# A change to a kernel

A Trainium2 kernel in raw Bass. Each change is traced through the code before it is run; then its result is given, and at the end why.

## The inputs

From the reference program:

~~~python
D_MODEL = 1024
BATCH = 1
SEQ = 256
DEPTH = 2
D_MIX = D_MODEL
MLA_HEADS = 8
NOPE_DIM = 64
ROPE_DIM = 32
V_DIM = 64
QK_DIM = NOPE_DIM + ROPE_DIM
Q_RANK = 256
KV_RANK = 128
MLA_WIDTH = MLA_HEADS * V_DIM
LRU_WIDTH = D_MIX - MLA_WIDTH
LRU_BLOCKS = 8
LRU_BLOCK = LRU_WIDTH // LRU_BLOCKS
CONV_WIDTH = 4
LRU_C = 8.0
IN_SPLITS = (Q_RANK, Q_RANK + KV_RANK, Q_RANK + KV_RANK + ROPE_DIM,
             Q_RANK + KV_RANK + ROPE_DIM + LRU_WIDTH)
IN_COLS = Q_RANK + KV_RANK + ROPE_DIM + 2 * LRU_WIDTH
D_FF = 2816
N_EXPERTS = 8
TOP_K = 2
D_FF_EXPERT = 3584
N_DENSE = (DEPTH + 1) // 2
N_MOE = DEPTH // 2
ROPE_THETA = 10000.0
Q_BLOCK = 128
EPS = 1e-6
kernel_name = "hymba_mla_rglru_moe_adaln_trunk"
~~~

The reference program's inputs, by name, type and shape:

~~~text
x: float32 [1, 256, 1024]
c: float32 [1, 1024]
positions: int32 [1, 256]
w_ada: float32 [2, 2, 1024, 3072]
b_ada: float32 [2, 2, 3072]
norm_gain: float32 [2, 2, 1024]
w_in: float32 [2, 1024, 1440]
latent_gain: float32 [2, 384]
w_q_up: float32 [2, 256, 768]
w_kv_up: float32 [2, 128, 1024]
q_gain: float32 [2, 96]
k_gain: float32 [2, 96]
conv_w: float32 [2, 4, 512]
conv_b: float32 [2, 512]
w_a: float32 [2, 8, 64, 64]
b_a: float32 [2, 512]
w_x: float32 [2, 8, 64, 64]
b_x: float32 [2, 512]
lru_lambda: float32 [2, 512]
out_gain: float32 [2, 1024]
w_out: float32 [2, 1024, 1024]
ffn_w_gate: float32 [1, 1024, 2816]
ffn_w_up: float32 [1, 1024, 2816]
ffn_w_down: float32 [1, 2816, 1024]
router_w: float32 [1, 1024, 8]
moe_w_gate: float32 [1, 8, 1024, 3584]
moe_w_up: float32 [1, 8, 1024, 3584]
moe_w_down: float32 [1, 8, 3584, 1024]
~~~

## The kernel

This version passes the check below. Parts that the changes do not touch are left out, as marked.

~~~python
from contextlib import ExitStack
import numpy as np
import concourse.bass as bass
from concourse import mybir
from concourse.alu_op_type import AluOpType as ALU
F32 = mybir.dt.float32
F32R = mybir.dt.float32r
I32 = mybir.dt.int32
U32 = mybir.dt.uint32
ACT = mybir.ActivationFunctionType
AX = mybir.AxisListType.X
P = 128
EPS = 1e-6
NEG = -1e30
GELU_A = 0.044715
GELU_B = float(np.sqrt(2.0 / np.pi))
FT = 2
EFT = 4
SLOTS = 7
SPLITS = 3
TWO_PI = 2.0 * np.pi
def cody_waite():
    c1 = 6.28125
    c2 = float(np.round((TWO_PI - c1) * 2.0 ** 21) / 2.0 ** 21)
    return c1, c2, float(np.float32(TWO_PI - c1 - c2))
def trunk(nc, x_in, c_in, pos_in, w_ada, b_ada, norm_gain, w_in, latent_gain, w_q_up, w_kv_up, q_gain, k_gain,
          conv_w, conv_b, w_a, b_a, w_x, b_x, lru_lambda, out_gain, w_out, ffn_gate, ffn_up, ffn_down,
          router_w, moe_gate, moe_up, moe_down, out):
    _, SEQ, D = x_in.shape
    DEPTH = w_ada.shape[0]
    IN_COLS = w_in.shape[2]
    Q_RANK = w_q_up.shape[1]
    KV_RANK = w_kv_up.shape[1]
    LRU = conv_w.shape[2]
    TAPS = conv_w.shape[1]
    QK = q_gain.shape[1]
    NOPE = 64
    ROPE = QK - NOPE
    HALF = ROPE // 2
    H = w_q_up.shape[2] // QK
    V = w_kv_up.shape[2] // H - NOPE
    RAW = Q_RANK + KV_RANK
    D_FF = ffn_gate.shape[2]
    NE = router_w.shape[2]
    D_FFE = moe_gate.shape[3]
    LAT = Q_RANK + KV_RANK + ROPE
    NT = SEQ // P
    KD = D // P
    LT = LRU // P
    FW = FT * P
    CHUNKS = D_FF // FW
    EW = EFT * P
    ECHUNKS = D_FFE // EW
    SCALE = float(QK) ** -0.5
# ... lines 55 to 57 left out
    with ExitStack() as ctx:
        def sb(name, cols, dt=F32):
            return ctx.enter_context(nc.sbuf_tensor(name, [P, cols], dt))
        def two_views(name, cols):
            with nc.sbuf_tensor(f"{name}_r", [P, cols], F32R) as rounded:
                pass
            return sb(name, cols), rounded
        sems = {}
        def sem(name):
            if name not in sems:
                sems[name] = ctx.enter_context(nc.semaphore(name))
            return sems[name]
        ps = ctx.enter_context(nc.psum_tensor("ps", [P, 8, 512], F32))
        PIECE = KD * EW
        HALFP = PIECE // 2
        arena = sb("arena", SLOTS * PIECE)
        CELL = 3 * D
        CELLS = SLOTS * PIECE // CELL
# ... lines 76 to 79 left out
        F, Fr = two_views("F", 3724)
        ident = sb("ident", P)
        identr = ctx.enter_context(nc.sbuf_tensor("identr", [P, P], F32R))
# ... lines 83 to 91 left out
        cact = sb("cact", KD)
# ... lines 93 to 95 left out
        rs = sb("rs", 48)
        mx = sb("mx", 2 * H)
        den = sb("den", 2 * H)
        mark = sb("mark", 16)
        posm = sb("posm", NT * NE)[:, :].rearrange("p (t e) -> p t e", t=NT)
        wts = sb("wts", NT * NE)[:, :].rearrange("p (t e) -> p t e", t=NT)
# ... lines 102 to 105 left out
        tokens, tokensr = two_views("tokens", 3 * D)
        def part(buf, at, *dims):
            n = int(np.prod(dims))
            v = buf[:, at:at + n]
            if len(dims) == 1:
                return v
            names = "abcd"[:len(dims)]
            return v.rearrange(f"p ({' '.join(names)}) -> p {' '.join(names)}",
                               **{k: d for k, d in zip(names[1:], dims[1:])})
# ... lines 115 to 132 left out
        PT = part(work, 5632, NT + 1, H, P)
# ... lines 134 to 157 left out
        fl = part(Fr, 2 * FT * SEQ, 2, FT * SEQ)
        hTh = part(tokensr, 0, KD, P)
        hTl = part(tokensr, KD * P, KD, P)
        fTs = part(tokensr, 2 * KD * P, 2, EFT * P)
        hnat = part(F, 0, NT, D)
        e_tg = part(F, 2048, EW)
        e_hid = part(F, 2560, EW)
        fTs_last = part(Fr, 2048, 2, EFT * P)
        sel = part(F, 3072, NT, P)
        swT = part(F, 3328, NT * P)
        rowbuf = part(work, 12800, 512)
        cpad = part(work, 17728, KD, 63)
        pick = part(work, 18232, 8)
        gacc = lq.rearrange("p i n -> p (i n)")
        ynat = hT[:, 0:KD // 2, :].rearrange("p k n -> p (k n)")
        gate_cols = part(tokens, 0, KD, P)
        gate_row = hT[:, KD // 2:KD, :].rearrange("p k n -> p (k n)")
        pos_i = sb("pos_i", NT, I32)
        pos_f = sb("pos_f", NT)
        ivf = part(work, 2 * P, HALF)
# ... lines 178 to 180 left out
        SPLIT0, TOKENS = CELLS, CELLS + 2 * SPLITS * HALFP // CELL
        def place(cell, cols):
            if cell < CELLS:
                return arena[:, cell * CELL:cell * CELL + cols]
            if cell < TOKENS:
                return split[:, (cell - SPLIT0) * CELL:(cell - SPLIT0) * CELL + cols]
            return tokens[:, 0:cols]
# ... lines 188 to 192 left out
        fills = [("ada", 0, k, c, []) for k, c in enumerate(SS0)]
# ... lines 194 to 202 left out
        GATE = (((0, 1, 1, 2 * D), (1, 1, 2, 2 * D), (2, 1, TOKENS, 2 * D), (3, 3, 5, 0), (6, 2, 6, 0)),
                ((0, 3, 1, 0), (3, 3, 2, 0), (6, 2, 0, 0)))
        STEPS = [("gate", 0, k) for k in range(KD)] + [("ada", 1, k) for k in range(KD)]
# ... lines 206 to 241 left out
        NP = len(pieces)
        HP = 2 * NP
# ... lines 244 to 256 left out
        def fill_sem(cell):
            return sem("small_in" if cell is None else f"place{cell}_in")
        def late_sem(cell):
            return sem(f"late{cell}_in")
        def wait_fill(eng, kind, a, i):
            cell, value = landed[kind, a, i]
            eng.wait_ge(late_sem(cell) if (kind, a) == ("ada", 2) else fill_sem(cell), value)
            return cell
        def ada_cols(a):
            return 2 * D if a < 2 else 3 * D
        def gate_home(a):
            return place(0, CELL)[:, 2 * D:] if a == 0 else place(11, CELL)[:, 2 * D:]
        def gate_piece(a, i):
            k0, n, cell, at = GATE[a][i]
            return (part(place(cell, CELL)[:, at:at + n * D], 0, n, D),
                    w_ada[0, a, k0 * P:(k0 + n) * P, 2 * D:].rearrange("(k p) n -> p k n", p=P))
        def unit(kind, c):
            at = (WORK0 + 2 * (c % 3)) * CELL + "gud".index(kind) * HALFP
            return arena[:, at:at + HALFP]
        TABLE = 2 * NE + 1
        COUNT = 2 * TABLE
        def fT_parts(c):
            both = fTs_last if c == ECHUNKS - 1 else fTs
            return both[:, 0, :], both[:, 1, :]
        def piece_slot(i):
            return i % SLOTS
        def piece_half(j):
            j = j % HP
            at = piece_slot(j // 2) * PIECE + (j % 2) * HALFP
            return arena[:, at:at + HALFP]
        def bank2(b, n=2):
            return ps[:, b:b + n, :].rearrange("p b n -> p (b n)")
        up_done = {c: 2 * pieces.index(("u", c)) + 1 for c in range(ECHUNKS)}
        turn_after = {up_done[c] + (2 if c < ECHUNKS - 1 else 1): c for c in range(ECHUNKS)}
        GATHER_AFTER = up_done[ECHUNKS - 1]
        SWT_AFTER = SPLIT_H_AFTER = GATHER_AFTER + 2
# ... lines 293 to 297 left out
        def _(sp):
            sp.dma_start(x[:, :, :], x_in[0].rearrange("(t p) d -> p t d", p=P)).then_inc(sem("x_in"), 16)
            def piece(i, e):
                kind, c = pieces[i]
                at = piece_slot(i) * PIECE
                es = bass.ds(e, 1)
                if kind == "d":
                    src = moe_down[0, es, c * EW:(c + 1) * EW, :].rearrange("e (f p) n -> p (e f) n", p=P)
                    dst = part(arena, at, EFT, D)
                else:
                    w = moe_gate if kind == "g" else moe_up
                    src = w[0, es, :, c * EW:(c + 1) * EW].rearrange("e (k p) f -> p (e k) f", p=P)
                    dst = part(arena, at, KD, EW)
                sp.dma_start(dst, src).then_inc(sem(f"piece{piece_slot(i)}_in"), 16)
# ... lines 312 to 353 left out
            def rest(p, e, n0, n1):
                for i in range(n0, n1):
                    n = i + (pieces[min(i + 1, NP - 1)] == ("d", 0))
                    if pieces[i] != ("d", 0):
                        sp.wait_ge(sem("w_lo"), p * HP + 2 * (n - SLOTS) + 2)
                    piece(i, e)
# ... lines 360 to 362 left out
            AHEAD = (SPLITS + 1) // 2
# ... lines 364 to 373 left out
        def _(pool):
            g = nc.gpsimd
            g.memset(ident[:, :], 0.0).then_inc(sem("g0"), 1)
            g.memset(ones[:, :], 1.0).then_inc(sem("g0"), 1)
            g.memset(zero[:, :], 0.0).then_inc(sem("g0"), 1)
# ... lines 379 to 393 left out
            for l in range(DEPTH):
# ... lines 395 to 405 left out
                pool.wait_ge(sem("pad"), l + 1)
                g.memset(mark[:, 0:1], 0.0).then_inc(sem("wbd_zero"), 1)
                if l == 0:
                    for kind, a, k, cell, waits in late:
                        for name, value in waits:
                            pool.wait_ge(sem(name), value)
                        if kind == "gate":
                            dst, src = gate_piece(a, k)
                            g.dma_start(dst, src).then_inc(sem("late_gate_in"), 16)
                            continue
                        g.dma_start(place(cell, 3 * D), w_ada[a // 2, a % 2, k * P:(k + 1) * P, :])\
                            .then_inc(late_sem(cell), 16)
            pool.wait_ge(sem("hnat_ps"), 1)
            g.memset(swT, 0.0).then_inc(sem("no_outputs"), 1)
            g.memset(ynat, 0.0).then_inc(sem("no_outputs"), 1)
            pool.wait_ge(sem("no_outputs"), 2)
            g.memset(mark[:, 3:4], 0.0).then_inc(sem("y_sb"), 1)
        @block.tensor
        def _(pe):
            mm = nc.tensor.matmul
            tr = nc.tensor.transpose
            def ada_rows(k):
                w = place(wait_fill(pe, "ada", 0, k), 2 * D)
                for r in range(4):
                    last = mm(ps[32 * r:32 * r + 32, 7, :], cpad[:, k, 31 - r:63 - r], w[:, 512 * r:512 * r + 512],
                              start=k == 0, stop=k == KD - 1, skip_group_check=True)
                last.then_inc(sem("ada_row"), 1)
            def row_columns(rows, bank):
                for i in range(4):
                    last = mm(ps[:, bank, 8 * i:8 * i + 8], rows[:, i * P:(i + 1) * P], pick, start=True, stop=True)
                return last
            def ada_reduce(acc, n, bank, last_step):
                pe.wait_ge(sem("ada_step"), last_step)
                for j in range(n):
                    last = mm(ps[:, bank, j:j + 96], acc[:, j * P:(j + 1) * P], ones[:, 0:96],
                              start=True, stop=True)
                last.then_inc(sem("ada_red"), 1)
            def norm_transposes(n, meanwhile=None):
                b0 = 4 * (n % 2)
                for t in range(NT):
                    pe.wait_ge(sem("xn"), 2 * n + t + 1)
                    for j in range(KD):
                        last = tr(ps[:, b0 + j // 2, (j % 2) * SEQ + t * P:(j % 2) * SEQ + (t + 1) * P],
                                  xn[:, t, j * P:(j + 1) * P], ident[:, :])
                    if t == 0 and meanwhile:
                        meanwhile()
                last.then_inc(sem("xT_ps"), 1)
            def gate_row_sums(acc, bank):
                for half in range(2):
                    last = mm(ps[:, bank + half, :], ones[:, :], acc[:, 512 * half:512 * half + 512], start=True, stop=True)
                last.then_inc(sem("grow_ps"), 1)
            def h_ready(n):
                pe.wait_ge(sem("hT_act"), n + 1)
                pe.wait_ge(sem("hT_dve"), n + 1)
            def residual_transposes(n):
                pe.wait_ge(sem("yg"), 1)
                for t in range(NT):
                    for j in range(KD):
                        last = tr(ps[:, 2 * t + j // 4, (j % 4) * P:(j % 4 + 1) * P], ygT[:, j, t * P:(t + 1) * P],
                                  ident[:, :])
                last.then_inc(sem("res_ps"), 1)
# ... lines 467 to 479 left out
                def win(k, a, b):
                    return parts[k // 2][:, k % 2, a:b]
                def latents(t, k):
                    return mm(ps[:, 4 + t, 0:LAT], hT[:, k, t * P:(t + 1) * P], win(k, 0, LAT),
                              start=(k == 0), stop=(k == KD - 1), skip_group_check=True)
                def recurrent(which, k):
                    b0 = (6, 0)[which]
                    for i in range(LT):
                        c0 = LAT + which * LRU + i * P
                        last = mm(ps[:, b0 + i // 2, (i % 2) * SEQ:(i % 2 + 1) * SEQ], win(k, c0, c0 + P),
                                  hT[:, k, :], start=(k == 0 and i % 2 == 0), stop=(k == KD - 1),
                                  skip_group_check=True)
                    return last
# ... lines 493 to 535 left out
                def turn_qk(t):
                    bq, bk = ((4, 2), (6, 0))[t]
                    pe.wait_ge(sem("qk"), 2 * l + t + 1)
                    pe.wait_ge(sem("v"), 2 * l + t + 1)
                    for src, b0 in ((qn, bq), (kn, bk)):
                        for h in range(H):
                            last = tr(ps[0:QK, b0 + h // 4, (h % 4) * P:(h % 4 + 1) * P], src[:, t, h, :], ident[:, :])
                        last.then_inc(sem("qkT_ps"), 1)
                def gates(g):
                    for i in range(LT):
                        last = mm(ps[:, 2 + i // 2, (i % 2) * SEQ:(i % 2 + 1) * SEQ], wbd[:, g, i, :], lx[:, i, :],
                                  start=True, stop=True)
                    last.then_inc(sem("rg_ps"), 1)
# ... lines 549 to 611 left out
                def project(t, half, k0, bank):
                    for k in range(k0, k0 + LT):
                        last = mm(ps[:, bank, :], mT[:, k, t * P:(t + 1) * P],
                                  parts[k // 3][:, k % 3, half * 512:(half + 1) * 512], start=(k == k0),
                                  stop=(k == k0 + LT - 1))
                    last.then_inc(sem("wout_done"), 1)
# ... lines 618 to 636 left out
                def triple(out_, w, xh, xl, first, last_):
                    h, lo = (s[:, w[0], w[1]:w[1] + P] for s in (wh, wl))
                    mm(out_, h, xh, start=first, stop=False, skip_group_check=True)
                    mm(out_, h, xl, start=False, stop=False, skip_group_check=True)
                    return mm(out_, lo, xh, start=False, stop=last_, skip_group_check=True)
# ... lines 642 to 668 left out
            def experts():
                def behind_first_tile():
                    for i in range(SPLITS):
                        mm(ps[:, 0, 0:1], ident[:, :], zero[:, 0:1], start=True, stop=True).then_inc(sem("w_used"), 1)
                    ada_reduce(place(TOKENS, 3 * D), 3 * KD, 1, step["ada", 3, KD - 1])
                norm_transposes(3, behind_first_tile)
# ... lines 675 to 700 left out
                pe.wait_ge(sem("meta"), 1)
                pe.wait_ge(sem("gate_row"), 1)
                gather(0)
                weights(0)
                passes = pe.value_load(meta[0:1, COUNT:COUNT + 1], min_val=NE, max_val=2 * NE)
                with pe.Fori(0, passes) as p:
                    one_pass(p)
                last_spread(passes)
            def gather(p):
                pe.wait_ge(sem("sel"), 2 * p + 1)
                for k in range(KD):
                    for t in range(NT):
                        last = mm(ps[:, 2 + k // 4, (k % 4) * P:(k % 4 + 1) * P], hnat[:, t, k * P:(k + 1) * P],
                                  sel[:, t, :], start=(t == 0), stop=(t == NT - 1))
                    if k % 4 == 3:
                        last.then_inc(sem("gath_ps"), 1)
            def weights(p):
                pe.wait_ge(sem("sel"), 2 * p + 2)
                for t in range(NT):
                    last = tr(ps[:, 7, t * P:(t + 1) * P], sel[:, t, :], ident[:, :])
                last.then_inc(sem("swT_ps"), 1)
            def spread(p, t):
                pe.wait_ge(sem("y_sb"), p + 1)
                if t == 0:
                    pe.wait_ge(sem("hT_lo"), 2 * p + 2)
                pe.wait_ge(sem("x_add"), 2 * p + t + 1)
                for half in range(2):
                    last = mm(ps[:, 2 + half, :], swT[:, t * P:(t + 1) * P], ynat[:, half * 512:(half + 1) * 512],
                              start=True, stop=True)
                last.then_inc(sem("spread_ps"), 1)
            def last_spread(p):
                pe.wait_ge(sem("y_sb"), p + 1)
                pe.wait_ge(sem("hT_lo"), 2 * p + 2)
                pe.wait_ge(sem("x_add"), 2 * p + 1)
                for t in range(NT):
                    for half in range(2):
                        mm(ps[:, 2 - 2 * t + half, :], swT[:, t * P:(t + 1) * P],
                           ynat[:, half * 512:(half + 1) * 512], start=True, stop=True)\
                            .then_inc(sem("last_ps"), 1)
            def one_pass(p):
                def triple(out_, xh, xl, at, n, first, last_):
                    b, c0 = at
                    h, lo = wh[:, b, c0:c0 + n], wl[:, b, c0:c0 + n]
                    mm(out_, xh, h, start=first, stop=False, skip_group_check=True)
                    mm(out_, xh, lo, start=False, stop=False, skip_group_check=True)
                    return mm(out_, xl, h, start=False, stop=last_, skip_group_check=True)
                for j in range(HP):
                    kind, c = pieces[j // 2]
                    half = j % 2
                    if kind == "g" and c == 0:
                        pe.wait_ge(sem("hT_lo"), 2 * p + half + 1)
                    if kind == "g" and c == 1 and half == 0:
                        pe.wait_ge(sem("x_add"), 2 * p + 3)
                    if kind == "d" and half == 0:
                        pe.wait_ge(sem("fT_lo"), p * ECHUNKS + c + 1)
                    pe.wait_ge(sem("w_lo"), p * HP + j + 1)
                    if kind == "d":
                        for f in range(EFT // 2):
                            ff = half * EFT // 2 + f
                            for n in range(2):
                                last = triple(ps[:, 4 + n, :], *(x_[:, ff * P:(ff + 1) * P] for x_ in fT_parts(c)),
                                              (j % SPLITS, f * D + n * 512), 512, c == 0 and ff == 0,
                                              c == ECHUNKS - 1 and ff == EFT - 1)
                    else:
                        for k in range(KD // 2):
                            kk = half * KD // 2 + k
                            last = triple(ps[:, 2 * (c % 2) + (kind == "u"), :], hTh[:, kk, :], hTl[:, kk, :],
                                          (j % SPLITS, k * EW), EW, kk == 0, kk == KD - 1)
                    last.then_inc(sem("w_used"), 1)
                    if j in (0, 2):
                        spread(p, j // 2)
                    if j == GATHER_AFTER:
                        gather(p + 1)
                    if j in turn_after:
                        c = turn_after[j]
                        pe.wait_ge(sem("e_hid"), p * ECHUNKS + c + 1)
                        if c == 1:
                            pe.wait_ge(sem("swT"), p + 1)
                        for f in range(EFT):
                            last = tr(ps[:, 6 + c % 2, f * P:(f + 1) * P], e_hid[:, f * P:(f + 1) * P], ident[:, :])
                        last.then_inc(sem("fT_ps"), 1)
                    if j == SWT_AFTER:
                        weights(p + 1)
# ... lines 784 to 786 left out
            tr(ps[0:QK, 0, 224:228], rowsC[0:4, :], ident[0:4, 0:4])
            tr(ps[:, 0, P:P + 96], rowsB[0:96, :], ident[0:96, 0:96]).then_inc(sem("cols_ps"), 1)
            pe.wait_ge(sem("cols_in"), 1)
            for l in range(DEPTH):
# ... lines 791 to 796 left out
        def _(act):
            A = nc.scalar.activation
# ... lines 799 to 817 left out
            act.wait_ge(sem("cols_in"), 1)
            A(cact[:, :], colA[:, C0:C0 + KD], ACT.Tanh, scale=0.5).then_inc(sem("a_set"), 1)
            A(m2ls[:, :], colA[:, LM:LM + 8], ACT.Abs).then_inc(sem("a_set"), 1)
            act.wait_ge(sem("a_set"), 2)
# ... lines 822 to 824 left out
            act.wait_ge(sem("consts"), 3)
            A(identr[:, :], ident[:, :], ACT.Copy).then_inc(sem("a_set"), 1)
            A(maskr, mask, ACT.Copy).then_inc(sem("a_set"), 1)
            roots = [0]
            def root(n, at=0):
                roots[0] += 1
                act.wait_ge(sem("ms"), roots[0])
                A(rs[:, at:at + n], st[:, at:at + n], ACT.Sqrt).then_inc(sem("root"), 1)
            def norm(n, meanwhile=None):
                if n == 0:
# ... lines 835 to 840 left out
                if n == 0:
                    act.wait_ge(sem("ada_row"), KD)
                    A(rowbuf, ps[:, 7, :], ACT.Copy).then_inc(sem("row_sb"), 1)
                if meanwhile:
                    meanwhile()
# ... lines 846 to 852 left out
            def gate_evac(n):
                act.wait_ge(sem("gate_ok"), 2)
                for j in range(KD // 2):
                    last = A(ygT[:, j, :], ps[:, 4 + j // 2, (j % 2) * SEQ:(j % 2 + 1) * SEQ], ACT.Copy,
                             scale=adav[:, n, 16 + j:17 + j])
                last.then_inc(sem("yg_a"), 1)
            def mixer(l):
# ... lines 860 to 868 left out
                act.wait_ge(sem("rec_ps"), 2 * l + 1)
                A(xp[:, :, TAPS - 1:], bank2(6).rearrange("p (i n) -> p i n", i=LT), ACT.Copy).then_inc(sem("xp"), 1)
                act.wait_ge(sem("xp"), l + 1)
                for i in range(LT):
# ... lines 873 to 875 left out
                act.wait_ge(sem("rec_ps"), 2 * l + 2)
                A(gr, bank2(0).rearrange("p (i n) -> p i n", i=LT), ACT.Copy).then_inc(sem("rec_sb"), 1)
                act.wait_ge(sem("rec_sb"), l + 1)
                A(lq, gr, ACT.Square).then_inc(sem("g_sq"), 1)
                def squares(t):
# ... lines 881 to 890 left out
                    A(v_sb[:, t, :].rearrange("p (h n) -> p h n", h=H), kv[:, :, NOPE:NOPE + V], ACT.Copy,
                      scale=rs[:, 33 + 3 * t:34 + 3 * t]).then_inc(sem("v"), 1)
                def turned_q(t, bq):
                    act.wait_ge(sem("qkT_ps"), 4 * l + 2 * t + 1)
                    A(qT[0:QK, :, t * P:(t + 1) * P], ps[0:QK, bq:bq + 2, :].rearrange("p b (h n) -> p (b h) n", h=4),
                      ACT.Copy, scale=gainc[0:QK, 4 + l:5 + l]).then_inc(sem("qT"), 1)
                squares(0)
                root(24)
# ... lines 899 to 907 left out
                def gate_tanh(g, dst):
                    act.wait_ge(sem("rg_ps"), 2 * l + g + 1)
                    for i in range(LT):
                        last = A(dst[:, i, :], ps[:, 2 + i // 2, (i % 2) * SEQ:(i % 2 + 1) * SEQ], ACT.Tanh,
                                 bias=hb[:, g * 8 + l * LT + i:g * 8 + l * LT + i + 1], scale=0.5)
                    last.then_inc(sem("rg"), 1)
                def exps(n, buf, b0, keys, at, heads):
                    act.wait_ge(sem("nmax"), 3 * l + n + 1)
                    per = 512 // keys
                    for h in heads:
                        src = ps[:, b0 + (h - heads[0]) // per, (h % per) * keys:(h % per + 1) * keys]
                        last = A(buf[:, h, :], src, ACT.Exp, bias=mx[:, at + h:at + h + 1], scale=SCALE,
                                 accum_out=den[:, at + h:at + h + 1])
                    last.then_inc(sem("p"), 1)
# ... lines 922 to 933 left out
                act.wait_ge(sem("pT_ps"), 3 * l + 1)
                A(PT[:, 0, :, :].rearrange("p h n -> p (h n)"), bank2(4), ACT.Copy).then_inc(sem("pT_a"), 1)
                exps(1, s1, 6, SEQ, 0, list(range(0, 4)))
                exps(2, s1, 0, SEQ, 0, list(range(4, 8)))
                act.wait_ge(sem("pT_ps"), 3 * l + 3)
                A(PT[:, 1, 4:8, :].rearrange("p h n -> p (h n)"), ps[:, 6, :], ACT.Copy).then_inc(sem("pT_a"), 1)
                act.wait_ge(sem("lq_free"), l + 1)
                act.wait_ge(sem("lt"), 2 * l + 2)
# ... lines 942 to 958 left out
            def dense():
                def high(n):
                    kind, c = units[n]
                    act.wait_ge(sem(f"ffn_{kind}{c % 3}_in"), 16 * (c // 3 + 1))
                    if n >= SPLITS:
                        act.wait_ge(sem("f_wused"), n - SPLITS + 1)
                    A(wh[:, n % SPLITS, :], unit(kind, c), ACT.Copy).then_inc(sem("f_hi"), 1)
                norm(1, lambda: high(0))
                for half, ready in enumerate(("hT_act", "hT_dve")):
# ... lines 968 to 972 left out
                for n, (kind, c) in enumerate(units):
                    if kind == "u":
                        act.wait_ge(sem("f_wused"), n + 1)
                        A(f_tg, ps[:, 2 * (c % 2), :], ACT.Tanh, scale=0.5).then_inc(sem("f_tanh"), 1)
                        act.wait_ge(sem("f_hid"), c + 1)
                        A(fh[:, c % 2, :], f_hid, ACT.Copy).then_inc(sem("fh"), 1)
                    if n + SPLITS < len(units):
                        high(n + SPLITS)
                act.wait_ge(sem("f_wused"), len(units))
                gate_evac(1)
            def experts():
                norm(3, lambda: [high(0, j) for j in range(SPLITS)])
                act.wait_ge(sem("hnat_ps"), 1)
                A(hnat[:, 0, :], bank2(0), ACT.Copy).then_inc(sem("hnat"), 1)
                act.wait_ge(sem("w_dif"), 1)
                A(st[:, 8:10], st[:, 8:10], ACT.Exp).then_inc(sem("w_exp"), 1)
                act.wait_ge(sem("gate_ps"), 1)
                A(gate_row, bank2(6), ACT.Copy).then_inc(sem("gate_row"), 1)
                act.wait_ge(sem("meta"), 1)
                passes = act.value_load(meta[0:1, COUNT:COUNT + 1], min_val=NE, max_val=2 * NE)
# ... lines 993 to 995 left out
            def high(p, j):
                i = j // 2
                n = NP // SLOTS * p + i // SLOTS + 1
                act.wait_ge(sem(f"piece{piece_slot(i)}_in"), 16 * n)
                act.wait_ge(sem("w_used"), p * HP + j + 1)
                A(wh[:, j % SPLITS, :], piece_half(j), ACT.Copy).then_inc(sem("w_hi"), 1)
            def high_h(p):
                for half in range(2):
                    act.wait_ge(sem("gath_ps"), 2 * p + half + 1)
                    A(hTh[:, half * 4:half * 4 + 4, :].rearrange("p k n -> p (k n)"), ps[:, 2 + half, :], ACT.Copy)\
                        .then_inc(sem("hT_hi"), 1)
            def one_pass(p):
                for j in range(HP):
                    if j == 3:
                        act.wait_ge(sem("spread_ps"), 2 * p + 2)
                        act.wait_ge(sem("swT_ps"), p + 1)
                        A(swT, ps[:, 7, 0:NT * P], ACT.Copy).then_inc(sem("swT"), 1)
                    if j in silu_after:
                        c = silu_after[j]
                        act.wait_ge(sem("w_used"), p * HP + j + 1 + SPLITS)
                        A(e_tg, ps[:, 2 * (c % 2), :], ACT.Tanh, scale=0.5).then_inc(sem("e_tanh"), 1)
                    if j in turn_after:
                        act.wait_ge(sem("fT_ps"), p * ECHUNKS + turn_after[j] + 1)
                        A(fT_parts(turn_after[j])[0], ps[:, 6 + turn_after[j] % 2, :], ACT.Copy)\
                            .then_inc(sem("fT_hi"), 1)
                    if j == SPLIT_H_AFTER:
                        high_h(p + 1)
                    high(p, j + SPLITS)
# ... lines 1024 to 1030 left out
        def _(dve):
            v = nc.vector
            chain = [0]
            def link(ins):
                chain[0] += 1
                ins.then_inc(sem("dve"), 1)
                dve.wait_ge(sem("dve"), chain[0])
# ... lines 1038 to 1059 left out
            def rstd(n, inv, at=0, src=None):
                roots[0] += 1
                v.tensor_scalar(st[:, at:at + n], st[:, at:at + n] if src is None else src, inv, EPS, ALU.mult, ALU.add)\
                    .then_inc(sem("ms"), 1)
                dve.wait_ge(sem("root"), roots[0])
                link(v.reciprocal(rs[:, at:at + n], rs[:, at:at + n]))
            def normalise(n, t):
                dve.wait_ge(sem("ss_n"), 2 * n + t + 1)
                rstd(1, 1.0 / D, t)
                if n == 0:
                    dve.wait_ge(sem("x_in"), 16)
                v.tensor_scalar(xn[:, t, :], x[:, t, :], rs[:, t:t + 1], None, ALU.mult).then_inc(sem("xn"), 1)
            dve.wait_ge(sem("cols_ps"), 1)
            dve.wait_ge(sem("g0"), 5)
# ... lines 1074 to 1081 left out
            link(v.tensor_tensor(cact[:, :], cact[:, :], colA[:, C0:C0 + KD], ALU.mult))
            v.tensor_copy(mark[:, 4:5], cact[:, 0:1]).then_inc(sem("setup"), 1)
            dve.wait_ge(sem("g0"), 5)
            v.tensor_copy(cpad[:, :, 31], cact[:, :]).then_inc(sem("cpad"), 1)
            dve.wait_ge(sem("consts"), 1)
            v.tensor_reduce(pick, ident.rearrange("p (g r) -> p r g", g=4)[:, 0:8, :], AX, ALU.add)\
                .then_inc(sem("cpad"), 1)
            for i in range(4):
# ... lines 1090 to 1103 left out
                if i == 1:
# ... lines 1105 to 1108 left out
                    for j in range(2):
# ... lines 1110 to 1121 left out
                        link(v.tensor_scalar(ang[:, j, :, :], ang[:, j, :, :], -3.1415925, 3.1415925, ALU.max, ALU.min))
                    v.tensor_copy(mark[:, 5:6], cact[:, 0:1]).then_inc(sem("ang"), 1)
                if i == 2:
                    dve.wait_ge(sem("a_set"), 4)
                    v.tensor_copy(mark[:, 6:7], cact[:, 0:1]).then_inc(sem("setup"), 1)
                if i == 3:
                    normalise(0, 0)
                    normalise(0, 1)
            def modulation(a):
                dve.wait_ge(sem("ada_red"), (1, 2, 4, 5)[a])
                if a == 0:
                    link(v.tensor_tensor(adav[:, 0, 0:16].rearrange("p (r i) -> p r i", r=4),
                                         ps[:, 6, 0:32].rearrange("p (i r) -> p r i", i=4)[:, 0:4, :],
                                         colB[:, 0:16].rearrange("p (r i) -> p r i", r=4), ALU.add))
                else:
                    n = 3 * KD if a == 3 else 2 * KD
                    link(v.tensor_tensor(adav[:, a, 0:n], ps[:, (0, 0, 3, 1)[a], 0:n], colB[:, 24 * a:24 * a + n], ALU.add))
                v.scalar_tensor_tensor(out=adaA[:, a, :], in0=adav[:, a, 8:16], scalar=1.0,
                                       in1=colA[:, NG + 8 * a:NG + 8 * a + 8], op0=ALU.add, op1=ALU.mult)\
                    .then_inc(sem("mod"), 1)
            def gate_value(a):
                dve.wait_ge(sem("ada_red"), 3)
                v.tensor_tensor(adav[:, a, 16:24], ps[:, 2, 0:KD], colB[:, 24 * a + 16:24 * a + 24], ALU.add)\
                    .then_inc(sem("gate_ok"), 1)
                dve.wait_ge(sem("gate_ok"), 2)
            def gate_broadcast(a, bank):
                dve.wait_ge(sem("grow_ps"), a // 2 + 1)
                dve.wait_ge(sem("bias_in"), 16 * (a // 2 + 1))
                v.tensor_tensor(gate_home(a), bank2(bank), gate_home(a), ALU.add).then_inc(sem("gate_ok"), 1)
# ... lines 1151 to 1165 left out
            def residual(n):
                for j in range(KD // 2, KD):
                    last = v.tensor_scalar(ygT[:, j, :], ps[:, 4 + j // 2, (j % 2) * SEQ:(j % 2 + 1) * SEQ],
                                           adav[:, n, 16 + j:17 + j], None, ALU.mult)
                link(last)
                dve.wait_ge(sem("yg_a"), 1)
                v.tensor_copy(mark[:, 7:8], cact[:, 0:1]).then_inc(sem("yg"), 1)
                dve.wait_ge(sem("res_ps"), 1)
                for t in range(NT):
                    v.tensor_tensor(x[:, t, :], x[:, t, :], bank2(2 * t), ALU.add).then_inc(sem("x_new"), 1)
                dve.wait_ge(sem("x_new"), 2 * n + 2)
            def bc(col, n):
                return col.unsqueeze(2).broadcast_to([P, col.shape[1], n])
            def rope_tables(l):
                for i in range(2):
                    g1, g2 = (gains[:, 2 * l + i:2 * l + i + 1, a:a + HALF].broadcast_to([P, NT, HALF])
                              for a in (0, HALF))
                    cos, sin = cs[:, :, 0, :], cs[:, :, 1, :]
                    for half, at, table, gain in ((0, 0, cos, g1), (0, HALF, sin, g2), (1, 0, sin, g1),
                                                  (1, HALF, cos, g2)):
                        last = v.tensor_tensor(rt[:, i, :, half, at:at + HALF], table, gain, ALU.mult)
                link(last)
            def rope(dst, src, tables, shape, tmp):
                for half in range(2):
                    last = v.tensor_tensor(tmp[half].rearrange(*shape[0], **shape[1]), src, tables[half], ALU.mult)
                link(last)
                v.tensor_tensor(dst[:, :, 0:HALF], tmp[0][:, :, 0:HALF], tmp[0][:, :, HALF:ROPE], ALU.subtract)
                link(v.tensor_tensor(dst[:, :, HALF:ROPE], tmp[1][:, :, 0:HALF], tmp[1][:, :, HALF:ROPE], ALU.add))
# ... lines 1194 to 1266 left out
                def row_max(n, b0, nb, keys, at):
                    dve.wait_ge(sem("s_ps"), 3 * l + n + 1)
                    m = mx[:, at:at + nb * 512 // keys]
                    link(v.tensor_reduce(m, bank2(b0, nb).rearrange("p (h n) -> p h n", n=keys), AX, ALU.max))
                    v.tensor_scalar(m, m, -SCALE, None, ALU.mult).then_inc(sem("nmax"), 1)
# ... lines 1272 to 1302 left out
                def heads_out(t):
                    dve.wait_ge(sem("o_ps"), 2 * l + t + 1)
                    v.tensor_tensor(osb[:, t, :, :], ps[:, 2 + t, :].rearrange("p (h n) -> p h n", h=H),
                                    bc(den[:, (1 - t) * H:(2 - t) * H], V), ALU.mult).then_inc(sem("o_sb"), 1)
# ... lines 1307 to 1322 left out
                def update(t, half, n, scale):
                    bank = (4 + 2 * t + half, 2 * t + half)[n]
                    cols = slice(512 * half, 512 * half + 512)
                    dve.wait_ge(sem("wout_done"), 8 * l + 4 * n + 2 * t + half + 1)
                    link(v.scalar_tensor_tensor(out=yx[:, half, :], in0=ps[:, bank, :], scalar=scale,
                                                in1=gate_home(2 * l)[:, cols], op0=ALU.mult, op1=ALU.mult))
                    ins = v.tensor_tensor(x[:, t, cols], x[:, t, cols], yx[:, half, :], ALU.add)
                    if n and half:
                        ins.then_inc(sem("x_new"), 1)
                    else:
                        link(ins)
# ... lines 1334 to 1353 left out
            def dense():
                def low(n):
                    dve.wait_ge(sem("f_hi"), n + 1)
                    v.tensor_tensor(wl[:, n % SPLITS, :], unit(*units[n]), wh[:, n % SPLITS, :].bitcast(F32),
                                    ALU.subtract).then_inc(sem("f_lo"), 1)
                norm(1, lambda: low(0))
                dve.wait_ge(sem("hT_dve"), 2)
# ... lines 1361 to 1389 left out
            def experts():
# ... lines 1391 to 1399 left out
                for t in range(NT):
# ... lines 1401 to 1412 left out
                    link(last)
                v.tensor_copy(mark[:, 10:11], cact[:, 0:1]).then_inc(sem("chosen"), 1)
                v.tensor_copy(mark[:, 11:12], cact[:, 0:1]).then_inc(sem("w_dif"), 1)
                dve.wait_ge(sem("hnat_ps"), 1)
                v.tensor_copy(hnat[:, 1, :], bank2(2)).then_inc(sem("hnat"), 1)
                dve.wait_ge(sem("w_exp"), 1)
                link(v.tensor_scalar(st[:, 10:12], st[:, 8:10], 1.0, None, ALU.add))
# ... lines 1420 to 1447 left out
                first_of = part(F, 3032, TABLE)
                link(v.tensor_reduce(expert_of, started, AX, ALU.add))
                link(v.tensor_reduce(first_of, starts, AX, ALU.max))
                link(v.tensor_scalar(expert_of, expert_of, -1.0, None, ALU.add))
                link(v.tensor_tensor(first_of, iota[:, 0:TABLE], first_of, ALU.subtract))
                link(v.tensor_scalar(first_of, first_of, 1.0, None, ALU.min))
                link(v.tensor_copy(meta[:, 0:TABLE], expert_of))
                link(v.tensor_copy(meta[:, TABLE:COUNT], first_of))
                v.tensor_copy(mark[:, 14:15], cact[:, 0:1]).then_inc(sem("meta"), 1)
                v.tensor_copy(mark[:, 2:3], cact[:, 0:1]).then_inc(sem("x_add"), 1)
                select(0)
                low_h(0)
                passes = dve.value_load(meta[0:1, COUNT:COUNT + 1], min_val=NE, max_val=2 * NE)
                with dve.Fori(0, passes) as p:
                    one_pass(p)
                for t in range(NT):
                    for half in range(2):
                        dve.wait_ge(sem("last_ps"), 2 * t + half + 1)
                        cols = slice(512 * half, 512 * half + 512)
                        v.tensor_tensor(x[:, t, cols], x[:, t, cols], ps[:, 2 - 2 * t + half, :], ALU.add)\
                            .then_inc(sem("x_final"), 1)
            def low(p, j):
                dve.wait_ge(sem("w_hi"), p * HP + j + 1)
                v.tensor_tensor(wl[:, j % SPLITS, :], piece_half(j), wh[:, j % SPLITS, :].bitcast(F32),
                                ALU.subtract).then_inc(sem("w_lo"), 1)
            def low_h(p):
                for half in range(2):
                    dve.wait_ge(sem("hT_hi"), 2 * p + half + 1)
                    v.tensor_tensor(hTl[:, half * 4:half * 4 + 4, :].rearrange("p k n -> p (k n)"),
                                    ps[:, 2 + half, :],
                                    hTh[:, half * 4:half * 4 + 4, :].rearrange("p k n -> p (k n)").bitcast(F32),
                                    ALU.subtract).then_inc(sem("hT_lo"), 1)
            def select(p, weigh=(False, True)):
                e = dve.value_load(meta[0:1, bass.ds(p, 1)], min_val=0, max_val=NE - 1)
                second = dve.value_load(meta[0:1, bass.ds(p + TABLE, 1)], min_val=0, max_val=1)
                slots = iota[:, bass.ds(second * P, P)]
                for weighted in weigh:
                    if weighted:
                        dve.wait_ge(sem("gath_ps"), 2 * p + 2)
                    for t in range(NT):
                        place_ = posm[:, t, bass.ds(e, 1)]
                        last = v.tensor_scalar(sel[:, t, :], slots, place_, wts[:, t, bass.ds(e, 1)] if weighted
                                               else None, ALU.is_equal, *((ALU.mult,) if weighted else ()))
                    last.then_inc(sem("sel"), 1)
            def add(p, t):
                dve.wait_ge(sem("spread_ps"), 2 * p + t + 1)
                v.tensor_tensor(x[:, t, :], x[:, t, :], bank2(2), ALU.add).then_inc(sem("x_add"), 1)
            def one_pass(p):
                for j in range(HP):
                    if j in (0, 2):
                        add(p, j // 2)
                    if j == 10:
                        dve.wait_ge(sem("swT_ps"), p + 1)
                        select(p + 1, (False,))
                    if j in silu_after:
                        c = silu_after[j]
                        dve.wait_ge(sem("e_tanh"), p * ECHUNKS + c + 1)
                        b = 2 * (c % 2)
                        v.scalar_tensor_tensor(out=e_tg, in0=e_tg, scalar=1.0, in1=ps[:, b, :], op0=ALU.add,
                                               op1=ALU.mult).then_inc(sem("e_mid"), 1)
                        dve.wait_ge(sem("e_mid"), p * ECHUNKS + c + 1)
                        v.scalar_tensor_tensor(out=e_hid, in0=e_tg, scalar=0.5, in1=ps[:, b + 1, :], op0=ALU.mult,
                                               op1=ALU.mult).then_inc(sem("e_hid"), 1)
                    if j in turn_after:
                        c = turn_after[j]
                        dve.wait_ge(sem("fT_hi"), p * ECHUNKS + c + 1)
                        high, low_ = fT_parts(c)
                        v.tensor_tensor(low_, ps[:, 6 + c % 2, :], high.bitcast(F32), ALU.subtract)\
                            .then_inc(sem("fT_lo"), 1)
                    if j == GATHER_AFTER + 1:
                        select(p + 1, (True,))
                    if j == SPLIT_H_AFTER:
                        low_h(p + 1)
                    if j == HP - 1:
                        dve.wait_ge(sem("w_used"), (p + 1) * HP + SPLITS)
                        v.tensor_tensor(ynat, bank2(4), gate_row, ALU.mult).then_inc(sem("y_sb"), 1)
                    low(p, j + SPLITS)
            for l in range(DEPTH):
                mixer(l)
                if l == 0:
                    dense()
                else:
                    experts()
_INS = ["x", "c", "positions", "w_ada", "b_ada", "norm_gain", "w_in", "latent_gain", "w_q_up", "w_kv_up", "q_gain",
        "k_gain", "conv_w", "conv_b", "w_a", "b_a", "w_x", "b_x", "lru_lambda", "out_gain", "w_out", "ffn_w_gate",
        "ffn_w_up", "ffn_w_down", "router_w", "moe_w_gate", "moe_w_up", "moe_w_down"]
def kernel(**inputs):
# ... lines 1535 to 1538 left out
    for name in _INS:
        a = np.ascontiguousarray(inputs[name])
        arrays[f"in_{name}"] = a
        args.append(nc.dram_tensor(f"in_{name}", a.shape, mybir.dt.from_np(a.dtype), kind="ExternalInput").ap())
    shape = arrays["in_x"].shape
    args.append(nc.dram_tensor("out_x", shape, F32, kind="ExternalOutput").ap())
# ... lines 1545 to 1548 left out
~~~

## The check

Each version is built for the chip and then run in the instruction-level simulator with its race detector on. The run must end, and the outputs must be finite and agree with the reference within bounds. A version can fail by a data race, a semaphore race, a deadlock, NaN or inf, wrong values, a read of memory that it has not written, or a refusal by the build. The simulator fills memory that was never written with NaN and refuses most reads of bytes that still belong to an earlier tile.

## Change 1, to the kernel above

~~~diff
--- before.py
+++ after.py
@@ -164,7 +164,12 @@
         e_hid = part(F, 2560, EW)
         fTs_last = part(Fr, 2048, 2, EFT * P)
         sel = part(F, 3072, NT, P)
-        swT = part(F, 3328, NT * P)
+        swTr = part(Fr, 3328, NT * P)
+        swT = swTr.bitcast(F32)
+        yh = part(tokensr, 2 * KD * P, D)
+        yl = part(Fr, 2048, D)
+        w_tok = rs[:, 32:34]
+        w_slot = rs[:, 34:35]
         rowbuf = part(work, 12800, 512)
         cpad = part(work, 17728, KD, 63)
         pick = part(work, 18232, 8)
@@ -707,7 +712,7 @@
                     one_pass(p)
                 last_spread(passes)
             def gather(p):
-                pe.wait_ge(sem("sel"), 2 * p + 1)
+                pe.wait_ge(sem("sel"), p + 1)
                 for k in range(KD):
                     for t in range(NT):
                         last = mm(ps[:, 2 + k // 4, (k % 4) * P:(k % 4 + 1) * P], hnat[:, t, k * P:(k + 1) * P],
@@ -715,23 +720,25 @@
                     if k % 4 == 3:
                         last.then_inc(sem("gath_ps"), 1)
             def weights(p):
-                pe.wait_ge(sem("sel"), 2 * p + 2)
-                for t in range(NT):
-                    last = tr(ps[:, 7, t * P:(t + 1) * P], sel[:, t, :], ident[:, :])
+                for t in range(NT):
+                    tr(ps[:, 7, t * P:(t + 1) * P], sel[:, t, :], ident[:, :])
+                for t in range(NT):
+                    last = mm(ps[:, 7, NT * P:NT * P + 1], sel[:, t, :], w_tok[:, t:t + 1], start=(t == 0),
+                              stop=(t == NT - 1))
                 last.then_inc(sem("swT_ps"), 1)
-            def spread(p, t):
-                pe.wait_ge(sem("y_sb"), p + 1)
-                if t == 0:
-                    pe.wait_ge(sem("hT_lo"), 2 * p + 2)
-                pe.wait_ge(sem("x_add"), 2 * p + t + 1)
-                for half in range(2):
-                    last = mm(ps[:, 2 + half, :], swT[:, t * P:(t + 1) * P], ynat[:, half * 512:(half + 1) * 512],
-                              start=True, stop=True)
-                last.then_inc(sem("spread_ps"), 1)
+            def spread(p):
+                pe.wait_ge(sem("yl"), p + 1)
+                pe.wait_ge(sem("hT_lo"), 2 * p + 2)
+                for t in range(NT):
+                    rows = swTr[:, t * P:(t + 1) * P]
+                    for half in range(2):
+                        cols = slice(half * 512, (half + 1) * 512)
+                        mm(ps[:, 2 + 2 * t + half, :], rows, yh[:, cols], start=True, stop=False)
+                        last = mm(ps[:, 2 + 2 * t + half, :], rows, yl[:, cols], start=False, stop=True)
+                    last.then_inc(sem("spread_ps"), 1)
             def last_spread(p):
                 pe.wait_ge(sem("y_sb"), p + 1)
                 pe.wait_ge(sem("hT_lo"), 2 * p + 2)
-                pe.wait_ge(sem("x_add"), 2 * p + 1)
                 for t in range(NT):
                     for half in range(2):
                         mm(ps[:, 2 - 2 * t + half, :], swT[:, t * P:(t + 1) * P],
@@ -750,8 +757,10 @@
                     if kind == "g" and c == 0:
                         pe.wait_ge(sem("hT_lo"), 2 * p + half + 1)
                     if kind == "g" and c == 1 and half == 0:
-                        pe.wait_ge(sem("x_add"), 2 * p + 3)
+                        pe.wait_ge(sem("x_add"), 2 * p + 1)
                     if kind == "d" and half == 0:
+                        if c == 0:
+                            pe.wait_ge(sem("x_add"), 2 * p + 2)
                         pe.wait_ge(sem("fT_lo"), p * ECHUNKS + c + 1)
                     pe.wait_ge(sem("w_lo"), p * HP + j + 1)
                     if kind == "d":
@@ -767,8 +776,8 @@
                             last = triple(ps[:, 2 * (c % 2) + (kind == "u"), :], hTh[:, kk, :], hTl[:, kk, :],
                                           (j % SPLITS, k * EW), EW, kk == 0, kk == KD - 1)
                     last.then_inc(sem("w_used"), 1)
-                    if j in (0, 2):
-                        spread(p, j // 2)
+                    if j == 2:
+                        spread(p)
                     if j == GATHER_AFTER:
                         gather(p + 1)
                     if j in turn_after:
@@ -1006,10 +1015,14 @@
                         .then_inc(sem("hT_hi"), 1)
             def one_pass(p):
                 for j in range(HP):
+                    if j == 0:
+                        act.wait_ge(sem("y_sb"), p + 1)
+                        A(yh, ynat, ACT.Copy).then_inc(sem("yh"), 1)
                     if j == 3:
                         act.wait_ge(sem("spread_ps"), 2 * p + 2)
                         act.wait_ge(sem("swT_ps"), p + 1)
-                        A(swT, ps[:, 7, 0:NT * P], ACT.Copy).then_inc(sem("swT"), 1)
+                        A(swTr, ps[:, 7, 0:NT * P], ACT.Copy)
+                        A(w_slot, ps[:, 7, NT * P:NT * P + 1], ACT.Copy).then_inc(sem("swT"), 1)
                     if j in silu_after:
                         c = silu_after[j]
                         act.wait_ge(sem("w_used"), p * HP + j + 1 + SPLITS)
@@ -1454,7 +1467,6 @@
                 link(v.tensor_copy(meta[:, 0:TABLE], expert_of))
                 link(v.tensor_copy(meta[:, TABLE:COUNT], first_of))
                 v.tensor_copy(mark[:, 14:15], cact[:, 0:1]).then_inc(sem("meta"), 1)
-                v.tensor_copy(mark[:, 2:3], cact[:, 0:1]).then_inc(sem("x_add"), 1)
                 select(0)
                 low_h(0)
                 passes = dve.value_load(meta[0:1, COUNT:COUNT + 1], min_val=NE, max_val=2 * NE)
@@ -1477,28 +1489,26 @@
                                     ps[:, 2 + half, :],
                                     hTh[:, half * 4:half * 4 + 4, :].rearrange("p k n -> p (k n)").bitcast(F32),
                                     ALU.subtract).then_inc(sem("hT_lo"), 1)
-            def select(p, weigh=(False, True)):
+            def select(p):
                 e = dve.value_load(meta[0:1, bass.ds(p, 1)], min_val=0, max_val=NE - 1)
                 second = dve.value_load(meta[0:1, bass.ds(p + TABLE, 1)], min_val=0, max_val=1)
                 slots = iota[:, bass.ds(second * P, P)]
-                for weighted in weigh:
-                    if weighted:
-                        dve.wait_ge(sem("gath_ps"), 2 * p + 2)
-                    for t in range(NT):
-                        place_ = posm[:, t, bass.ds(e, 1)]
-                        last = v.tensor_scalar(sel[:, t, :], slots, place_, wts[:, t, bass.ds(e, 1)] if weighted
-                                               else None, ALU.is_equal, *((ALU.mult,) if weighted else ()))
-                    last.then_inc(sem("sel"), 1)
+                for t in range(NT):
+                    v.tensor_scalar(sel[:, t, :], slots, posm[:, t, bass.ds(e, 1)], None, ALU.is_equal)
+                v.tensor_copy(w_tok.unsqueeze(2), wts[:, :, bass.ds(e, 1)]).then_inc(sem("sel"), 1)
             def add(p, t):
                 dve.wait_ge(sem("spread_ps"), 2 * p + t + 1)
-                v.tensor_tensor(x[:, t, :], x[:, t, :], bank2(2), ALU.add).then_inc(sem("x_add"), 1)
+                v.tensor_tensor(x[:, t, :], x[:, t, :], bank2(2 + 2 * t), ALU.add).then_inc(sem("x_add"), 1)
             def one_pass(p):
                 for j in range(HP):
-                    if j in (0, 2):
-                        add(p, j // 2)
+                    if j == 0:
+                        dve.wait_ge(sem("yh"), p + 1)
+                        v.tensor_tensor(yl, ynat, yh.bitcast(F32), ALU.subtract).then_inc(sem("yl"), 1)
+                    if j in (3, 4):
+                        add(p, j - 3)
                     if j == 10:
                         dve.wait_ge(sem("swT_ps"), p + 1)
-                        select(p + 1, (False,))
+                        select(p + 1)
                     if j in silu_after:
                         c = silu_after[j]
                         dve.wait_ge(sem("e_tanh"), p * ECHUNKS + c + 1)
@@ -1514,13 +1524,13 @@
                         high, low_ = fT_parts(c)
                         v.tensor_tensor(low_, ps[:, 6 + c % 2, :], high.bitcast(F32), ALU.subtract)\
                             .then_inc(sem("fT_lo"), 1)
-                    if j == GATHER_AFTER + 1:
-                        select(p + 1, (True,))
                     if j == SPLIT_H_AFTER:
                         low_h(p + 1)
                     if j == HP - 1:
                         dve.wait_ge(sem("w_used"), (p + 1) * HP + SPLITS)
-                        v.tensor_tensor(ynat, bank2(4), gate_row, ALU.mult).then_inc(sem("y_sb"), 1)
+                        dve.wait_ge(sem("swT"), p + 1)
+                        v.scalar_tensor_tensor(out=ynat, in0=bank2(4), scalar=w_slot, in1=gate_row, op0=ALU.mult,
+                                               op1=ALU.mult).then_inc(sem("y_sb"), 1)
                     low(p, j + SPLITS)
             for l in range(DEPTH):
                 mixer(l)
~~~

### Trace

1. Hunks in order.
 - Views: `swTr` is Fr 3328..3583 and `swT` its F32 bitcast. `yh` is tokensr 2048..3071, `yl` is Fr 2048..3071. `w_tok` is rs 32:34, `w_slot` is rs 34:35.
 - `gather` waits sel p+1. `weights` loses its wait and adds a matmul into bank 7 column 256.
 - `spread(p)` does both tiles into banks 2,3 and 4,5, from `yh`/`yl`. `last_spread` drops its x_add wait.
 - PE: g1 waits x_add 2p+1, d0 waits 2p+2, and the spread runs only at j=2.
 - ACT: `yh` copy at j=0; at j=3 `swTr` and `w_slot`.
 - DVE: initial x_add increment removed; `select` makes one unweighted mask plus `w_tok`; `yl` at j=0; adds at j=3 and 4; `ynat` is scaled by `w_slot`.

2. Arithmetic. HP=42, KD=8, ECHUNKS=7. `sel` is [token, slot], so its transpose is [slot, token], the lhsT that spread needs. `mm(ps[:, 7, NT * P:NT * P + 1], sel[:, t, :], w_tok[:, t:t + 1]` gives the slot's weight summed over tokens. A slot holds one token or none, so multiplying the y row by it equals the old weighting of `swT`. ACT writes `w_slot` for pass p at j=3 of pass p, and `ynat` of pass p uses it. Spread p+1 uses `swTr` of pass p. The pass indices agree. The mask is 0 or 1, and `yh + yl` restores y nearly to fp32, so rounding does not spoil the result.

3. x_add counts. The removed `mark[:, 2:3]` increment shifts the base to 0. Pass 0: add 0 gives 1, add 1 gives 2; g1 waits 1, d0 waits 2. Middle pass p=5: base 10, waits 11 and 12. Last pass: the total is 2*passes, and d0 there already waited for it. That wait stands before `last_spread` on PE, so the dropped line leaves no x or bank hole. Banks 2,3 there are further covered by hT_lo 2p+2.

4. Does the new order deadlock? ACT j=0 waits y_sb p+1; for p=0 Pool gives it. Later it comes from DVE j=41 after `dve.wait_ge(sem("w_used"), (p + 1) * HP + SPLITS)`, which needs weights up to half 41 of that pass. ACT and DVE made those by j=38. DVE j=0 waits yh, made first in ACT's pass. PE at j=2 waits yl and w_lo for half 2, issued in the previous pass or prologue. DVE j=3 waits spread_ps 2p+1 from PE j=2. ACT j=3 waits 2p+2 and swT_ps p+1, the latter from the prologue or from pass p-1. PE j=4, the first place g1 could stand after g0 and u0, waits for DVE j=3. No cycle.

5. Is `yl` clobbered while PE reads it? It covers `e_tg` (2048..2559), `e_hid` and `fTs_last`. The earliest possible up_done[0] is 3, and the silu's wait on w_used places it after PE's j. At ACT j=3 the block with `act.wait_ge(sem("spread_ps"), 2 * p + 2)` stands before the silu, so the Tanh into `e_tg` follows the reads. `e_hid` follows e_tanh. Going the other way, DVE writes `yl` after `ynat`, hence after every d6 matmul. At p=0, `first_of` (3032..3048) was consumed by linked DVE copies.

6. `yh` covers `fTs`. The ACT copy waits y_sb, which follows all d matmuls of the previous pass. The first write of `fTs` is at turn 0, no earlier than j=5, after spread_ps. At p=0 the adaLN accumulator in tokens was read by PE in `behind_first_tile`, ahead of the hnat_ps work that Pool waits for. Closed by that chain.

7. Sel reuse with the removed `gath_ps` wait. select(p+1) is at DVE j=10 behind `swT_ps` p+1. weights(p) follows gather(p) on PE, and matmuls complete in program order by the Trainium skill's TensorE page, so both readers of `sel` and `w_tok` are done. gather(p+1) waits sel p+2: selects 0..p+1 make exactly p+2. The increment sits on `w_tok`'s copy, last on VectorE's FIFO queue.

8. Bank 7: the removed `sel` wait in `weights` used to tie it to DVE's position after turn 5's subtract from bank 7. Is the tie still there? SWT_AFTER is up_done[6]+2. The definition of `pieces` is left out. Turn 6 happens at up_done[6]+1 and d6 needs its result, so the piece at up_done[6]+1 and +2 must be another one; with u6 taken as the last up piece it is d5 if the downs trail by one. `pe.wait_ge(sem("fT_lo"), p * ECHUNKS + c + 1)` with c=5 then precedes weights. If d5 came earlier it would also precede. This closes on the printed turn timing. The new matmul's start clears bank 7's bits, not the finished transposes. ACT reads bank 7 before `swT`, which PE awaits before turn 1.

9. Banks 4,5: `ynat` reads them, then y_sb, yh, yl and spread follow. d0 waits x_add 2p+2 after add(p,1) reads them. At j=2 the open sum is in bank 1 and g0's finished one in bank 0, so the starts clear nothing live.

10. Weight columns. `w_slot` is rewritten by ACT after spread_ps, hence after the previous `ynat`; DVE reads it behind `swT` p+1. `w_tok.unsqueeze(2)` and the `wts` slice are both [128,2,1]. The fused `ynat` has one PSUM tensor and one SBUF tensor, which VectorE allows by the Trainium skill's PSUM page. `ynat`'s overwrite follows the `yh` wait and DVE's own `yl`, whose completion PE needed for j=2.

11. Who writes `swTr` before spread 0? Pool's `g.memset(swT, 0.0)` writes the same tensor through the F32 bitcast; no_outputs, y_sb, yh and yl carry it to PE. Would the builder object to an F32 memset feeding an F32R operand? The printed lines do not show such a check, and the Trainium skill does not say; this leaves a residual risk of H. Later writes are rounded ACT copies. `yh` and `yl` are written in F32R form.

12. Weighing: no certain fault appears. The riskiest access is `yl` on top of `e_tg`, closed by ACT's spread_ps wait ahead of the first silu. Next is bank 7 in `weights`, closed by d5's fT_lo wait. The forecast is a pass, with the F32 memset of an F32R tensor and the unseen lines as the remaining doubt.

Verdict before the run: it passes the check (chance of passing: 77 in 100).

### Result

The version passed the check. It also gave the right result on a Trainium2 chip.

## Why change 1 passed

A near version was refused by the build:

~~~text
AssertionError: memset: ap has dtype dt.float32r, which MEMSET cannot write (the compiler back end fails NEFF generation with NCC_IXCG864, an ISA check); memset a float32 bitcast of the access pattern instead, ap.bitcast(dt.float32), which fills it with the constant's float32 bits (a float32r matmul truncates the low 12 mantissa bits of whatever the tile holds)
  line 1555, in kernel: trunk(nc, *args)
  line 378, in trunk: @block.gpsimd
  line 424, in _: g.memset(swTr, 0.0).then_inc(sem("no_outputs"), 1)
~~~

From that version to this one:

~~~diff
--- before.py
+++ after.py
@@ -165,6 +165,6 @@
         fTs_last = part(Fr, 2048, 2, EFT * P)
         sel = part(F, 3072, NT, P)
-        swT = part(F, 3328, NT * P)
         swTr = part(Fr, 3328, NT * P)
+        swT = swTr.bitcast(F32)
         yh = part(tokensr, 2 * KD * P, D)
         yl = part(Fr, 2048, D)
@@ -422,5 +422,5 @@
                             .then_inc(late_sem(cell), 16)
             pool.wait_ge(sem("hnat_ps"), 1)
-            g.memset(swTr, 0.0).then_inc(sem("no_outputs"), 1)
+            g.memset(swT, 0.0).then_inc(sem("no_outputs"), 1)
             g.memset(ynat, 0.0).then_inc(sem("no_outputs"), 1)
             pool.wait_ge(sem("no_outputs"), 2)
~~~

The nearest break is the first fill of `swTr`. `swTr = part(Fr, 3328, NT * P)` is float32r because `spread` uses it as an operand beside `yh` and `yl`, yet Pool must zero it before pass 0. The near version wrote `g.memset(swTr, 0.0)`, and the build refused it: the message says "ap has dtype dt.float32r, which MEMSET cannot write" and names the remedy. This version defines `swT = swTr.bitcast(F32)` and keeps `g.memset(swT, 0.0)`: same bytes, float32 output. The rule comes from the message. The truncation of the low 12 bits that it warns of costs nothing on zeros; later fills are `A(swTr, ps[:, 7, 0:NT * P], ACT.Copy)`, into the float32r view, of 0/1 masks.

Order holds too. `yl` lies over `e_tg` and `e_hid`, but ACT's `act.wait_ge(sem("spread_ps"), 2 * p + 2)` stands before the first Tanh of the pass. `sel` is refilled only after `dve.wait_ge(sem("swT_ps"), p + 1)`, and the shared index is sound because `weights(p)` follows `gather(p)` on TensorE. The row weight moves from `sel` to `w_slot` inside `ynat`, equal because a slot holds at most one token. The pass and the chip run agree.

The trace in hindsight. Step 11 decided it: it found that `g.memset(swT, 0.0)` writes the bytes through the F32 bitcast and asked whether the build would object. It left that open; the message closes it, since it prescribes exactly that bitcast. Steps 3, 5 and 7 close the ordering: x_add reaches 2p+2, the spread_ps wait precedes the first Tanh, and selects 0..p+1 give sel p+2. Step 8 rested on the left-out definition of `pieces` for the place of d5, and said so; step 4 also leans on it for g1, and step 6 on the left-out part of `experts`. The passing run and the chip result settle these as far as they were exercised.

To carry over. When a buffer becomes a float32r matmul operand, check the dtype of the view each existing writer uses: a memset cannot write the float32r view, while one through a float32 bitcast of the same bytes passes, here harmless because the fill is zero.
